# A change to a kernel

A Trainium2 kernel in raw Bass. Each change is traced through the code before it is run; then its result is given, and at the end why.

## The inputs

From the reference program:

~~~python
D_MODEL = 1024
BATCH = 1
SEQ = 256
DEPTH = 1
N_HEADS_A = 8
HEAD_DIM = 64
N_KV_GROUPS = 2
Q_PER_GROUP = N_HEADS_A // N_KV_GROUPS
D_ATTN = N_HEADS_A * HEAD_DIM
D_KV = N_KV_GROUPS * HEAD_DIM
CMP_BLOCK = 32
CMP_STRIDE = 16
CMP_HIDDEN = 256
SLC_BLOCK = 64
N_SELECT = 16
N_LOCAL = 2
WINDOW = 512
Q_CHUNK = 128
ATTN_SCALE = HEAD_DIM ** -0.5
NEG = -1e30
FORCE_SCORE = 1e4
D_RNN = D_MODEL
N_RNN_BLOCKS = 16
RNN_BLOCK = D_RNN // N_RNN_BLOCKS
CONV_WIDTH = 4
LRU_C = 8.0
D_FF = 4 * D_MODEL
EPS = 1e-6
IN_SIZES = (D_ATTN, D_KV, D_KV, D_KV, D_KV, D_KV, D_KV, N_HEADS_A * 3, D_RNN, D_RNN, D_MODEL, D_MODEL)
IN_SPLITS = tuple(int(v) for v in np.cumsum(IN_SIZES)[:-1])
D_IN = int(sum(IN_SIZES))
NA_HEADS = 8
NB_HEADS = 8
NB_KV_HEADS = 2
GRID_W = 64
NA_KH_MAX = 8
NA_KW = 16
WIN = 128
BLOCK = 128
ROPE_THETA = 10000.0
D_FF_2 = 2816
WIDTH_A = NA_HEADS * HEAD_DIM
WIDTH_BQ = NB_HEADS * HEAD_DIM
WIDTH_BKV = NB_KV_HEADS * HEAD_DIM
_drawn_inputs = setup_inputs
def setup_inputs(seed=0):
    out = dict(first_inputs(seed))
    for name, value in second_inputs(seed + 1).items():
        if name != "x":
            out[name + "_2"] = value
    return out
def setup_inputs(seed=0):
    import zlib
    import numpy as np
    out = dict(_drawn_inputs(seed))
    spreads = {}
    factors = {'norm1_w': 6.506,
     'cmp_pos_k': 8.0,
     'cmp_pos_v': 3.28,
     'conv_b': 3.733,
     'lru_b_a': 8.0,
     'lru_b_i': 8.0,
     'norm2_w': 2.992,
     'ffn1_norm_2': 6.591,
     'mix_norm_2': 8.0,
     'na_rpb_2': 6.469,
     'sink_logit_2': 8.0,
     'ffn2_norm_2': 7.382,
     'final_norm_2': 2.737}
    for name, (base, spread) in spreads.items():
        noise = np.random.default_rng([zlib.crc32(name.encode()), seed]).standard_normal(out[name].shape)
        drawn = base * np.exp(spread * noise) if base else spread * noise
        out[name] = __import__('jax').numpy.asarray(drawn.astype(out[name].dtype))
    for name, factor in factors.items():
        out[name] = (out[name] * factor).astype(out[name].dtype)
    return out
~~~

## The kernel

This version passes the check below. Parts that the changes do not touch are left out, as marked.

~~~python
from contextlib import ExitStack
import numpy as np
import concourse.bass as bass
from concourse import mybir
F32 = mybir.dt.float32
F32R = mybir.dt.float32r
ALU = mybir.AluOpType
ACT = mybir.ActivationFunctionType
AX_X = mybir.AxisListType.X
P = 128
T = 256
TT = T // P
D = 1024
KT = D // P
DH = 64
NH = 8
GR = 2
NC = 15
CH = 256
NPOS = 16
CW = 4
PW = 2048
R = 3
QSCALE = -(DH ** -0.5)
EPS = 1e-6
ROOT = D ** -0.5
BIG = 1e30
# ... lines 28 to 34 stand in the diff
ML_STEPS = 16
F1 = ML + 2 * ML_STEPS
# ... lines 37 to 45 left out
C_ID, C_MHALF, C_TRIU, C_ZERO, C_CAUS, C_PERM, C_CMP, C_VALID, C_NA, C_COS, C_SIN = (
# ... lines 47 to 52 left out
def constants():
# ... lines 54 to 59 left out
    for tt in range(TT):
# ... lines 61 to 72 left out
    half = DH // 2
# ... lines 74 to 78 left out
def build(nc, a, out):
    ctx = ExitStack()
    with ctx:
        def sb(name, shape, dt=F32):
            return ctx.enter_context(nc.sbuf_tensor(name, shape, dt))
        def sem(name):
            return ctx.enter_context(nc.semaphore(name))
        raw = sb("raw", [P, R, PW])
        wh = sb("wh", [P, R, PW], F32R)
        wl = sb("wl", [P, R, PW], F32R)
        actp = sb("actp", [P, 2, KT, T], F32R)
        acth, actl = actp[:, 0], actp[:, 1]
# ... lines 91 to 93 left out
        mrgl = sb("mrgl", [P, KT, T], F32R)
# ... lines 95 to 123 left out
        def carve(at, *shape):
            n = int(np.prod(shape))
            v = arena[:, at:at + n]
            names = "abcd"[:len(shape)]
            if len(shape) == 1:
                return v
            return v.rearrange("p (%s) -> p %s" % (" ".join(names), " ".join(names)),
                               **{k: s for k, s in zip(names, shape)})
        xrp = carve(0, KT, T + CW - 1)
        xc = carve(2080, KT, T)
        igx = carve(4128, KT, T)
        gru = carve(6176, KT, T)
        qT = carve(8224, 4, T)
# ... lines 137 to 143 stand in the diff
        atok = carve(14368, TT, NH * DH)
        flat = carve(4128, 2, NPOS * 2 * NC)
# ... lines 146 to 150 left out
        pcT = carve(8224, 4, P)
# ... lines 152 to 187 left out
        pair01 = ctx.enter_context(nc.psum_tensor("pair01", [P, 2, 512], F32))
        acc4 = ctx.enter_context(nc.psum_tensor("acc4", [P, 4, 512], F32))
        pair67 = ctx.enter_context(nc.psum_tensor("pair67", [P, 2, 512], F32))
        ps = [pair01[:, i, :] for i in range(2)] + [acc4[:, i, :] for i in range(4)] + [pair67[:, i, :] for i in range(2)]
        ident = cst[:, C_ID:C_ID + P]
# ... lines 193 to 207 left out
        nab_loaded = sem("nab_loaded")
        nab_ready = sem("nab_ready")
# ... lines 210 to 215 stand in the diff
        hi_ready = sem("hi_ready")
        lo_ready = sem("lo_ready")
        panel_done = sem("panel_done")
# ... lines 219 to 252 left out
        ks_evac = sem("ks_evac")
        kw_evac = sem("kw_evac")
        qst_hi = sem("qst_hi")
        qst_ready = sem("qst_ready")
        keys_ready = sem("keys_ready")
# ... lines 258 to 265 left out
        gates_ready = sem("gates_ready")
        hidt_ready = sem("hidt_ready")
# ... lines 268 to 274 stand in the diff
        sc_done = sem("sc_done")
        sc_read = sem("sc_read")
# ... lines 277 to 293 left out
        xr_evac = sem("xr_evac")
# ... lines 295 to 338 left out
        def pv(n, kt, dst):
            return dst[:, n % R, :].rearrange("p (k c) -> p k c", k=kt)
# ... lines 341 to 347 left out
        w_in, w_in2 = a["w_in"][0], a["w_in_2"][0]
        def up_src(w, col, width=256):
            return w[:, bass.ds(col, width)].rearrange("(k p) c -> p k c", p=P)
        def wide_src(w, u, col):
# ... lines 352 to 358 stand in the diff
        col2 = {}
        for u in range(2):
# ... lines 361 to 366 left out
        def _(sp):
            for tt in range(TT):
                sp.dma_start(xt[:, tt, :], a["x"][0, tt * P:(tt + 1) * P, :]).then_inc(x_loaded[tt], 16)
            sp.dma_start(cst[:, 0:C_FIRST], a["consts"][:, 0:C_FIRST]).then_inc(id_loaded, 16)
            sp.dma_start(vec[:, :], a["vectors"]).then_inc(vec_loaded, 16)
            def load(n, kt, src):
                if n >= R:
                    sp.wait_ge(lo_ready, n - R + 1)
                sp.dma_start(pv(n, kt, raw), src).then_inc(panel_loaded[n % R], 16)
            def load_in_loop(i, n, kt, src):
                sp.wait_ge(lo_ready, i * 6 + (n - R + 1))
                sp.dma_start(pv(n, kt, raw), src).then_inc(panel_loaded[n % R], 16)
# ... lines 379 to 388 left out
            for hf, loaded in enumerate((half_loaded, panel_loaded[0])):
                ks = slice(KT // 2 * hf, KT // 2 * (hf + 1))
                sp.dma_start(pv(0, KT, raw)[:, ks, :], up_src(w_in, col1[0])[:, ks, :]).then_inc(loaded, 16)
            for n in range(1, UPA):
                if n in CMPS:
                    name, u = ("cmp_k_w1", "cmp_v_w1")[CMPS.index(n) // 2], CMPS.index(n) % 2
                    load(n, KT, a[name][0, 1024 * u:1024 * (u + 1), :].rearrange("(k p) c -> p k c", p=P))
                elif n >= GB:
# ... lines 397 to 405 stand in the diff
            for u in range(4):
                load(UPR + u, 4, wide_src(a["w_up_rnn"][0], u, 0))
# ... lines 408 to 410 left out
            load(ML, KT, up_src(w1, 0))
            with sp.Fori(0, (ML_STEPS - 1) // 3) as i:
                for m in range(3):
                    n = ML + 1 + 2 * m
                    load_in_loop(i, n, KT, up_src(w1, i * 768 + 256 * (m + 1)))
# ... lines 416 to 430 left out
            for b in (0, 1, 3):
                tt, cs = half_row(b)
                sp.wait_ge(out_ready[b], 1)
                sp.dma_start(out[0, tt * P:(tt + 1) * P, cs], xs[:, tt, cs]).then_inc(stored, 16)
            sp.wait_ge(stored, 16 * 2 * TT)
        @block.gpsimd
        def _(pool):
# ... lines 438 to 446 left out
            def norm_root(r, weighted=False):
                for tt in range(TT):
                    t1, first, second = slice(tt, tt + 1), slice(2 * tt, 2 * tt + 1), slice(2 * tt + 1, 2 * tt + 2)
                    pool.wait_ge(ssq_ready, 4 * (r - 1) + order(r).index(2 * tt) + 1)
                    link(nc.gpsimd.tensor_scalar(part[:, t1], ssq[:, first], EPS, None, ALU.add))
                    pool.wait_ge(ssq_ready, 4 * (r - 1) + order(r).index(2 * tt + 1) + 1)
                    link(nc.gpsimd.tensor_tensor(var[:, t1], ssq[:, second], part[:, t1], ALU.add))
                    nc.gpsimd.tensor_tensor(rstd[:, t1], var[:, t1], mhalf[:, :], ALU.pow).then_inc(rstd_ready, 1)
                    if weighted:
                        pool.wait_ge(wsq_ready, order(r).index(2 * tt + 1) + 1)
# ... lines 457 to 472 left out
            for tt in range(TT):
                t1 = slice(tt, tt + 1)
                pool.wait_ge(left_squared, tt + 1)
                pool.wait_ge(right_squared, tt + 1)
# ... lines 477 to 483 stand in the diff
            pool.wait_ge(bd_zeroed, 1)
            for s, name in enumerate(("lru_w_a", "lru_w_i")):
                pairs = a[name][0].rearrange("(t e) i j -> e i t j", e=2)
                for e in range(2):
                    pool.dma_start(bd[DH * e:DH * (e + 1), :, s, DH * e:DH * (e + 1)], pairs[e]).then_inc(bd_loaded, 16)
# ... lines 489 to 495 left out
            pool.wait_ge(panel_done, ML)
# ... lines 497 to 502 left out
            for tt in range(TT):
                for i in range(4):
                    at = 4 * tt + i
                    for rr in range(2):
                        pool.wait_ge(panel_done, F1 + 3 + 2 * at + rr)
# ... lines 508 to 522 left out
            pool.wait_ge(panel_done, F2)
# ... lines 524 to 537 left out
        def own(odd):
            return slice(DH * odd, DH * odd + DH)
# ... lines 540 to 542 left out
        def head2(k):
            h = k % NH
            if k < NH:
                kh, kl = keys2(h // 4)
                return (qst[:, h, :], kh[:, h % 4, :], kl[:, h % 4, :],
                        [va[:, kt, DH * h:DH * (h + 1)] for kt in range(TT)])
            g = h // 4
            return (qst[:, h, :], mrgl[:, g, :], mrgl[:, GR + g, :],
                    [vbs[:, kt, g, :, :].rearrange("p s d -> p (s d)") for kt in range(TT)])
        def prob_of(k):
            return prob3 if k >= NH and k % 2 else prob2
# ... lines 554 to 559 stand in the diff
        UPR_BANKS = (LOW, LAST)
        GATE2_BANKS = (LAST, LOW)
        BR_BANKS = (LAST, LOW)
        MRG_BANKS = ((HIGH, LOW), ((2, 3), LAST))
        def places(slots):
            return {(QKV2 + at // 2, at % 2): k for k, at in enumerate(slots)}
# ... lines 566 to 571 left out
        def _(pe):
            def split(n):
                pe.wait_ge(lo_ready, n + 1)
            def three(out_, lh, ll, rh, rl, start, stop, **kw):
                nc.tensor.matmul(out_, lh, rh, start=start, stop=False, **kw)
                nc.tensor.matmul(out_, lh, rl, start=False, stop=False, **kw)
                return nc.tensor.matmul(out_, ll, rh, start=False, stop=stop, **kw)
            def feature_tile(n, kt, c, out_, ah, al):
                h, l = pv(n, kt, wh), pv(n, kt, wl)
                for k in range(kt):
                    last = three(out_, h[:, k, c * P:(c + 1) * P], l[:, k, c * P:(c + 1) * P],
                                 ah[:, k, :], al[:, k, :], k == 0, k == kt - 1)
                return last
# ... lines 585 to 616 left out
            def turn_part(j, b, ks):
                tt = b // 2
                src = xt if j else xs
                if j:
                    pe.wait_ge(x_summed, 4 * (j - 1) + BY_HALF.index(b) + 1)
# ... lines 622 to 631 left out
            def first_panel(n, outs, j):
# ... lines 633 to 658 left out
                last.then_inc(panel_done, 1)
# ... lines 660 to 707 left out
            def second_panel():
                h, l = pv(1, KT, wh), pv(1, KT, wl)
                pe.wait_ge(hi_ready, 2)
                for c in range(2):
                    cs, out_ = slice(c * P, (c + 1) * P), ps[1][:, c * T:(c + 1) * T]
# ... lines 713 to 724 left out
            def head_score(k):
                if k:
                    pe.wait_ge(masked, k)
                else:
                    pe.wait_ge(q_evac, 2)
                    pe.wait_ge(ks_evac, 1)
                    pe.wait_ge(kw_evac, 1)
                    pe.wait_ge(qst_ready, 2)
                    pe.wait_ge(keys_ready, 2)
# ... lines 734 to 752 left out
            def head_mix(k):
# ... lines 754 to 759 left out
                for e in range(2):
                    nc.tensor.matmul(ps[6][:, e * DH:(e + 1) * DH], probT[:, e * P:(e + 1) * P], vsw[:, 0, e, vs],
                                     start=True, stop=True)
                    for kt in range(TT):
                        c = (2 + 2 * e + kt) * P
                        m = nc.tensor.matmul(ps[6][:, (2 + e) * DH:(3 + e) * DH], probT[:, c:c + P], vsw[:, kt, e, vs],
                                             start=kt == 0, stop=kt == 1)
                m.then_inc(mixed, 1)
            def heads_between(n):
                if 0 <= n - HEADS - 3 < NH:
                    head_mix(n - HEADS - 3)
# ... lines 771 to 792 stand in the diff
                    pe.wait_ge(probT_ready, NH)
                elif n == GA + 2:
                    pe.wait_ge(gr_evac, 4)
                elif n == GB:
                    pe.wait_ge(ga_evac, 2)
                elif n == GB + 2:
                    pe.wait_ge(ga_evac, 4)
            opening_panel().then_inc(panel_done, 1)
            second_panel().then_inc(panel_done, 1)
            for n in range(KCVC, UPA):
                split(n)
                free_bank(n)
                if n in CMPS:
                    s, u = CMPS.index(n) // 2, CMPS.index(n) % 2
                    if n == CMPS[0]:
                        pe.wait_ge(flatl_ready, 1)
                    h, l = pv(n, KT, wh), pv(n, KT, wl)
                    for k in range(KT):
                        at = (u * KT + k) * 4 * NC
                        both = flat2[s][:, at:at + 4 * NC]
                        out_ = ps[7][0:4 * NC, s * CH:(s + 1) * CH]
                        nc.tensor.matmul(out_, both, h[:, k, :], start=u == 0 and k == 0, stop=False)
# ... lines 815 to 830 stand in the diff
                        m = nc.tensor.matmul(ps[5][0:48, 0:T], gw2[:, k, :], actl[:, k, :], start=False, stop=k == KT - 1)
                    m.then_inc(gates_done, 1)
# ... lines 833 to 843 stand in the diff
                        m = nc.tensor.matmul(ps[5][:, tt * 24:(tt + 1) * 24], gatT[:, tt * P:(tt + 1) * P],
                                             cst[0:48, C_TWOG:C_TWOG + 24], start=True, stop=True)
# ... lines 846 to 908 left out
            for u in range(2):
# ... lines 910 to 912 left out
                token_panel(UPA + u, UPA_BANKS[u], midh, midl, 0, True, True).then_inc(panel_done, 1)
            pe.wait_ge(rnnl_ready, 2)
            for u in range(4):
# ... lines 916 to 920 left out
                token_panel(UPR + u, UPR_BANKS[u // 2], acth, actl, 4 * (u % 2), u % 2 == 0, u % 2 == 1).then_inc(panel_done, 1)
# ... lines 922 to 924 left out
            def project(n0, e, sg):
                for u in range(4):
                    split(n0 + u)
                    pe.wait_ge(mrgl_ready, 4 * e + max(u + 1, 2))
                    down(n0 + u, 2 * u, mrgh, mrgl, u == 0, u == 3,
                         (1, 4)[e] if u == 3 else None).then_inc(panel_done, 1)
# ... lines 931 to 935 left out
            def ffn_up(n, pair, summed=None, between=None):
# ... lines 937 to 940 left out
                m.then_inc(panel_done, 1)
            ffn_first(ML, FIRST2, 1)
            def mlp_steps(i):
                for m in range(3):
                    n = ML + 1 + 2 * m
                    pe.wait_ge(lo_ready, i * 6 + (n + 1))
                    first = m == 0 and type(i) is int
                    ffn_up(n, pair01, None if first else i * 6 + (2 * m + 1))
                    pe.wait_ge(lo_ready, i * 6 + (n + 2))
# ... lines 950 to 952 left out
                    down(n + 1, 2 * m, midh, midl, first, False).then_inc(panel_done, 1)
# ... lines 954 to 958 left out
            down(F1 - 1, 2 * ((ML_STEPS - 1) % 3), midh, midl, False, True, 2).then_inc(panel_done, 1)
# ... lines 960 to 965 left out
            def swiglu(n0, f0, j):
# ... lines 967 to 969 left out
                def steps(i, opens=False, closes=None):
                    for m in range(2):
                        n = n0 + 2 + 3 * m
                        for b, (read, r0) in enumerate(((ff_gate, f0 - F1_F), (ff_prod, f0))):
                            pe.wait_ge(lo_ready, i * 6 + (n + b + 1))
# ... lines 975 to 979 left out
                        pe.wait_ge(lo_ready, i * 6 + (n + 3))
# ... lines 981 to 984 left out
                        down(n + 2, 2 * m, midh, midl, first, False, closes=closes if m else None).then_inc(panel_done, 1)
# ... lines 986 to 993 left out
                down(n, 2 * ((FF_STEPS - 1) % 2), midh, midl, False, True,
                     3 if n0 == F1 else None).then_inc(panel_done, 1)
            swiglu(F1, F1_F, 2)
            def score2(k):
# ... lines 998 to 1004 left out
                for tt in range(TT):
                    out_, s = ps[2][:, tt * T:(tt + 1) * T], q[:, tt * P:(tt + 1) * P]
# ... lines 1007 to 1064 left out
            for n in range(QKV2 + 1, BR):
                split(n)
                free_bank2(n)
                if n in col2:
                    for c in range(2):
                        m = feature_tile(n, KT, c, ps[n % 2][:, c * T:(c + 1) * T], acth, actl)
                        if c == 1:
                            m.then_inc(panel_done, 1)
# ... lines 1073 to 1075 left out
                else:
                    u = (n - (VA2 if n < GA2 else GA2)) % 4
                    token_panel(n, GATE2_BANKS[u // 2], acth, actl, 4 * (u % 2), u % 2 == 0, u % 2 == 1,
                                lambda: heads2(n, 0)).then_inc(panel_done, 1)
# ... lines 1080 to 1093 left out
            for u in range(2):
                for br, (ah, al) in enumerate(((midh, midl), (acth, actl))):
# ... lines 1096 to 1101 left out
                    token_panel(BR + 2 * u + br, BR_BANKS[br], ah, al, 0, True, True).then_inc(panel_done, 1)
# ... lines 1103 to 1107 left out
        def _(act):
            ac = [0]
            def link(ins):
                ac[0] += 1
                ins.then_inc(act_chain, 1)
# ... lines 1113 to 1118 stand in the diff
            def hi_in_loop(i, n):
                if n < END:
                    act.wait_ge(panel_loaded[n % R], i * 32 + 16 * (n // R + 1))
                    act.wait_ge(panel_done, i * 6 + (n - R + 1))
                    nc.scalar.activation(wh[:, n % R, :], raw[:, n % R, :], ACT.Copy).then_inc(hi_ready, 1)
            def weighted_sum(r, b):
                tt, cs = half_row(b)
                act.wait_ge(y_ready, order(r).index(b) + 1)
                nc.scalar.activation(sqy[:, tt, cs], xs[:, tt, cs], ACT.Square, scale=ROOT,
                                     accum_out=wsq[:, b:b + 1]).then_inc(wsq_ready, 1)
            def square_sum(r, weighted=False, apart=False, halves=range(2 * TT)):
                for b in halves:
                    tt, cs = half_row(b)
                    act.wait_ge(x_summed, 4 * (r - 1) + order(r).index(b) + 1)
# ... lines 1133 to 1136 left out
            def norm_hi(j, v, ks=range(KT)):
# ... lines 1138 to 1141 left out
                for k in ks:
                    act.wait_ge(xs_turned, 4 * j + k // 2 + 1)
                    nc.scalar.activation(acth[:, k, :], ps[TURNED[k // 2]][:, (k % 2) * T:(k % 2 + 1) * T],
                                         ACT.Copy, scale=norm_col(j, v, k)).then_inc(acth_ready, 1)
# ... lines 1146 to 1155 left out
            for tt in range(TT):
                act.wait_ge(rstd_ready, tt + 1)
                nc.scalar.activation(xs[:, tt, 0:512], xt[:, tt, 0:512], ACT.Copy, scale=rstd[:, tt:tt + 1]).then_inc(xs_left, 1)
            norm_hi(0, V_N1, range(KT // 2))
            act.wait_ge(panel_loaded[0], 16)
            nc.scalar.activation(wh[:, 0, PW // 2:PW], raw[:, 0, PW // 2:PW], ACT.Copy).then_inc(hi_ready, 1)
# ... lines 1162 to 1165 left out
            def done(n):
                act.wait_ge(panel_done, n + 1)
            def queries_hi(src, u):
# ... lines 1169 to 1179 stand in the diff
                for i, (c0, c1) in enumerate(((0, P), (P, 2 * P), (2 * P, 4 * P), (4 * P, 6 * P))):
                    m = nc.scalar.activation(prob[:, c0:c1], prob[:, c0:c1], ACT.Exp, scale=-1.0,
# ... lines 1182 to 1197 left out
            def head_copy(k):
# ... lines 1199 to 1201 left out
                nc.scalar.activation(probT[:, :], acc4[:, 2:4, :].rearrange("p b c -> p (b c)")[:, 0:768],
                                     ACT.Copy).then_inc(probT_ready, 1)
            def merge_hi(e, u):
                act.wait_ge(mrg_turned, 2 * e + u + 1)
                for i in range(2):
                    nc.scalar.activation(mrgh[:, 4 * u + 2 * i:4 * u + 2 * i + 2, :].rearrange("p a t -> p (a t)"),
                                         ps[MRG_BANKS[e][u][i]][:, :], ACT.Copy, scale=0.5).then_inc(mrgh_ready, 1)
            for n in range(ML):
                if n in (UPR + 3, WO + 1):
                    merge_hi(0, int(n == WO + 1))
                if n in (Q + 1, Q + 2):
                    u = n - Q - 1
                    done(n - 1)
                    bank = FIRST2 if u == 0 else ps[1][:, :].rearrange("p (a t) -> p a t", t=T)
                    nc.scalar.activation(qT[:, 2 * u:2 * u + 2, :], bank, ACT.Copy, scale=QSCALE).then_inc(q_evac, 1)
# ... lines 1217 to 1225 stand in the diff
                hi(n + 2)
                if n == CONV + 2:
                    lru_gates(0)
                k = n - HEADS - 1
# ... lines 1230 to 1233 left out
                if n == Q + 2:
# ... lines 1235 to 1237 left out
                    nc.scalar.activation(gw2[:, :, 0:24], gwr[:, :, :], ACT.Copy).then_inc(gw_hi, 1)
                if n == KCVC + 1:
# ... lines 1240 to 1253 stand in the diff
                    nc.scalar.activation(gates[:, :, :, :].rearrange("p t h b -> p (t h b)"), ps[5][:, 0:48], ACT.Tanh,
                                         scale=0.5).then_inc(gates_act, 1)
                if n == CHAIN:
                    done(CHAIN - 1)
                    nc.scalar.activation(hidt[0:4 * NC, :], ps[7][0:4 * NC, :], ACT.Copy).then_inc(hidt_ready, 1)
# ... lines 1259 to 1261 left out
                                         ACT.Gelu_apprx_tanh).then_inc(hid_ready, 1)
                if n - 1 in XRS:
# ... lines 1264 to 1270 stand in the diff
                if GRP < n <= GRP + 4:
                    u = n - GRP - 1
                    done(n - 1)
                    nc.scalar.activation(gru[:, 2 * u:2 * u + 2, :].rearrange("p a t -> p (a t)"), ps[(n - 1) % 2][:, :],
                                         ACT.Copy).then_inc(gr_evac, 1)
                for g0, sg, ev in ((GA, sga, ga_evac), (GB, sgb, gb_evac)):
                    if n in (g0 + 2, g0 + 4):
                        u = (n - g0) // 2 - 1
                        done(n - 1)
                        if g0 == GB and u == 0:
                            act.wait_ge(lru_done, KT)
                        for tt in range(TT):
                            nc.scalar.activation(sg[:, tt, 512 * u:512 * (u + 1)], ps[GATE_BANKS[u][tt]][:, :],
                                                 ACT.Tanh, scale=0.5).then_inc(ev, 1)
# ... lines 1285 to 1294 left out
                if n == GB + 2:
                    act.wait_ge(atok_turned, 1)
                    nc.scalar.activation(midh[:, 0:4, :].rearrange("p k t -> p (k t)"),
                                         pair67[:, :, :].rearrange("p b c -> p (b c)"), ACT.Copy).then_inc(midh_ready, 1)
                if n == UPA:
                    done(UPA - 1)
                    for hf in range(2):
                        act.wait_ge(rnn_ready, hf + 1)
                        nc.scalar.activation(acth[:, 4 * hf:4 * hf + 4, :], gru[:, 4 * hf:4 * hf + 4, :],
                                             ACT.Copy).then_inc(rnnh_ready, 1)
# ... lines 1305 to 1313 left out
            with act.Fori(0, (ML_STEPS - 1) // 3) as i:
                for m in range(3):
                    n = ML + 1 + 2 * m
                    act.wait_ge(panel_done, i * 6 + (n + 1))
# ... lines 1318 to 1322 left out
            def first_gate(n0):
                done(n0)
                nc.scalar.activation(ffr, pair01[:, :, 0:T], ACT.Copy).then_inc(gate_copied, 1)
            def swiglu(n0, f0):
# ... lines 1327 to 1337 left out
                def two_steps(i, last):
                    for m in range(2):
                        n = n0 + 2 + 3 * m
                        act.wait_ge(panel_done, i * 6 + (n + 1))
# ... lines 1342 to 1345 left out
                        act.wait_ge(panel_done, i * 6 + (n + 2))
# ... lines 1347 to 1362 left out
            def copy2(k):
# ... lines 1364 to 1366 left out
                nc.scalar.activation(to, ps[3][:, :], ACT.Copy).then_inc(probT_ready, 1)
            def low_rows(k):
                act.wait_ge(mixed, NH + k + 1)
                act.wait_ge(normed, NH + k)
                nc.scalar.activation(ylow[0:DH, :], ps[4][DH:2 * DH, 0:T], ACT.Copy).then_inc(ylow_ready, 1)
# ... lines 1372 to 1395 left out
            def out_hi(dst, i, bank, count):
                act.wait_ge(atok_turned, count)
                nc.scalar.activation(dst[:, 2 * i:2 * i + 2, :].rearrange("p k t -> p (k t)"), ps[bank][:, :],
                                     ACT.Copy).then_inc(midh_ready, 1)
            def gates2(n):
                for g0, sg, ev in ((GA2, sga2, ga_evac), (GB2, sgb2, gb_evac)):
                    if n in (g0 + 2, g0 + 4):
# ... lines 1403 to 1409 left out
                        for tt in range(TT):
                            nc.scalar.activation(sg[:, tt, 512 * u:512 * (u + 1)], ps[GATE2_BANKS[u][tt]][:, :], ACT.Tanh,
                                                 scale=hrstd[:, tt:tt + 1]).then_inc(ev, 1)
            for n in range(QKV2, F2):
# ... lines 1414 to 1416 left out
                if n == BR:
                    done(BR - 1)
                    for i in range(2):
                        act.wait_ge(normed, 2 * NH + 4 * i + 4)
                        nc.scalar.activation(acth[:, 2 * i:2 * i + 2, :], ybT[:, 2 * i:2 * i + 2, :], ACT.Copy).then_inc(midh_ready, 1)
# ... lines 1422 to 1424 left out
                if n - 1 in KA2:
                    u = KA2.index(n - 1)
                    act.wait_ge(ka_evac, u + 1)
                    for odd in range(2):
                        for half in range(2):
                            nc.scalar.activation(parity(keys2(u)[0][own(half)], 0, odd), kaT[own(odd), 2 * u:2 * u + 2, :],
                                                 ACT.Copy).then_inc(kst_hi, 1)
# ... lines 1432 to 1462 left out
                if n == QB + 1:
                    act.wait_ge(vb_turned, 1)
                    nc.scalar.activation(vbs[:, :, :, 0, :], ps[OUT_A][:, 0:T].rearrange("p (k g d) -> p k g d", k=TT, g=GR),
                                         ACT.Copy).then_inc(vbh_ready, 1)
# ... lines 1467 to 1480 left out
            def result(b, ys):
# ... lines 1482 to 1487 left out
                nc.scalar.activation(xs[:, tt, cs], xs[:, tt, cs], ACT.Copy, scale=rstd[:, tt:tt + 1]).then_inc(out_ready[b], 1)
# ... lines 1489 to 1500 left out
        def _(dve):
# ... lines 1502 to 1506 left out
            def lo(n):
                dve.wait_ge(hi_ready, n + 1)
                nc.vector.tensor_tensor(wl[:, n % R, :], raw[:, n % R, :], wh[:, n % R, :].bitcast(F32),
                                        ALU.subtract).then_inc(lo_ready, 1)
            def lo_in_loop(i, n):
                dve.wait_ge(hi_ready, i * 6 + (n + 1))
                nc.vector.tensor_tensor(wl[:, n % R, :], raw[:, n % R, :], wh[:, n % R, :].bitcast(F32),
                                        ALU.subtract).then_inc(lo_ready, 1)
# ... lines 1515 to 1531 left out
            def done(n):
                dve.wait_ge(panel_done, n + 1)
# ... lines 1534 to 1539 left out
            for tt in range(TT):
                dve.wait_ge(rstd_ready, tt + 1)
                nc.vector.tensor_scalar(xs[:, tt, 512:D], xt[:, tt, 512:D], rstd[:, tt:tt + 1], None, ALU.mult).then_inc(xs_right, 1)
                if tt == 0:
                    dve.wait_ge(half_loaded, 16)
                    nc.vector.tensor_copy(wh[:, 0, 0:PW // 2], raw[:, 0, 0:PW // 2]).then_inc(half_hi, 1)
# ... lines 1546 to 1553 left out
            nc.vector.tensor_tensor(wl[:, 0, PW // 2:PW], raw[:, 0, PW // 2:PW], wh[:, 0, PW // 2:PW].bitcast(F32),
                                    ALU.subtract).then_inc(lo_ready, 1)
# ... lines 1556 to 1576 left out
            def masked_min(out_, scores, mask, o, i, start=3e38):
                return nc.vector.tensor_tensor_reduce(out=out_, in0=scores, in1=mask, scale=1.0, scalar=start,
                                                      op0=ALU.add, op1=ALU.min, accum_out=nmax[:, o, i:i + 1])
            def queries_lo(src, u, at):
                dve.wait_ge(qst_hi, at)
                for odd in range(2):
                    m = nc.vector.tensor_tensor(parity(qst[own(1 - odd)], u, odd), src[own(odd), 2 * u:2 * u + 2, :],
                                                parity(qst[own(odd)], u, odd).bitcast(F32), ALU.subtract)
                m.then_inc(qst_ready, 1)
            def keys_lo(b, e):
                dve.wait_ge((ks_evac, kw_evac)[e], 1)
                for g in range(GR):
                    for half in range(2):
                        m = nc.vector.tensor_tensor(mrgl[own(half), 4 + 2 * g + e, :], b[own(g), 0:T],
                                                    mrgl[own(g), 2 * g + e, :].bitcast(F32), ALU.subtract)
# ... lines 1592 to 1599 stand in the diff
                for e in range(2):
                    masked_min(prob[:, e * P:(e + 1) * P], ps[2][:, e * P:(e + 1) * P], cst[:, C_CAUS:C_CAUS + P], o, e)
# ... lines 1602 to 1621 left out
            def conv(t):
                dve.wait_ge(xr_evac, t // 2 + 1)
# ... lines 1624 to 1650 left out
            def merge_tok_lo(e, u):
                for i in range(2):
                    at = 4 * u + 2 * i
                    dve.wait_ge(mrgh_ready, 4 * e + 2 * u + i + 1)
# ... lines 1655 to 1661 stand in the diff
                if n == KCVC + 1:
                    done(KCVC)
                    for s in range(2):
                        for l in range(2):
                            for g in range(GR):
                                first = ps[KCVC % 2][DH * g:DH * (g + 1), s * T + l:s * T + l + 1]
                                win = bass.AP(first.tensor, first.offset, [first.ap[0], [2, NPOS], [16, NC]])
                                dst = flat[DH * l:DH * (l + 1), s, :].rearrange("p (j g n) -> p j g n", g=GR, n=NC)[:, :, g, :]
                                pos = vec[DH * l:DH * (l + 1), V_PK + NPOS * s:V_PK + NPOS * (s + 1)]
                                m = nc.vector.tensor_tensor(dst, win, pos.unsqueeze(2).broadcast_to([DH, NPOS, NC]), ALU.add)
# ... lines 1672 to 1679 left out
                if n in (UPA + 1, UPA + 2):
                    done(n - 1)
                    for tt in range(TT):
                        gate_tok_a(sga, n - UPA - 1, tt, ps[UPA_BANKS[n - UPA - 1][tt]][:, :])
                if n in (UPR + 2, UPR + 4):
                    u = (n - UPR) // 2 - 1
                    done(n - 1)
                    if u == 0:
                        dve.wait_ge(upa_evac, 4)
                    for tt in range(TT):
# ... lines 1690 to 1699 stand in the diff
                if n == Q:
                    queries_lo(qT, 0, 1)
# ... lines 1702 to 1704 left out
                if n == KCVC + 1:
                    dve.wait_ge(gw_hi, 1)
                    nc.vector.tensor_tensor(gw2[:, :, 24:48], gwr[:, :, :], gw2[:, :, 0:24].bitcast(F32), ALU.subtract).then_inc(gw_lo, 1)
                if n == KCVC + 1:
                    for s in range(2):
# ... lines 1710 to 1716 stand in the diff
                    flat_gates = gates[:, :, :, :].rearrange("p t h b -> p (t h b)")
                    nc.vector.tensor_scalar(flat_gates, flat_gates, 0.5, 0.5, ALU.mult, ALU.add).then_inc(gates_ready, 1)
                    dve.wait_ge(gates_ready, 1)
                    dve.wait_ge(padded, 1)
                if n == CHAIN + 2:
                    dve.wait_ge(ckv_done, 1)
                    link(nc.vector.memset(vblk[:, :, :, :], 0.0))
                    for half in range(2):
                        nc.vector.tensor_copy(kcd[DH * half:DH * (half + 1), :, NC * half:NC * (half + 1)],
# ... lines 1726 to 1968 left out
            for n in range(QKV2, F2):
# ... lines 1970 to 1972 left out
                if n - 1 in (*QA2, QB, QB + 1):
                    done(n - 1)
                    dst, ev, u = ((qaT, qa_evac, QA2.index(n - 1)) if n - 1 < QB else (qbT, qb_evac, n - 1 - QB))
                    nc.vector.scalar_tensor_tensor(dst[:, 2 * u:2 * u + 2, :], bank, QSCALE, bc2, ALU.mult,
                                                   ALU.mult).then_inc(ev, 1)
                if n - 1 in KA2:
# ... lines 1979 to 1983 left out
                    for odd in range(2):
                        for half in range(2):
                            dve.wait_ge(kst_hi, 4 * u + 2 * odd + (1 + odd if half == 0 else 2))
# ... lines 1987 to 2006 left out
                if n == BR:
                    for i in range(2):
                        dve.wait_ge(midh_ready, 3 + i + 1)
                        nc.vector.tensor_tensor(actl[:, 2 * i:2 * i + 2, :], ybT[:, 2 * i:2 * i + 2, :],
                                                acth[:, 2 * i:2 * i + 2, :].bitcast(F32), ALU.subtract).then_inc(midl_ready, 1)
# ... lines 2012 to 2100 left out
~~~

## The check

Each version is built for the chip and then run in the instruction-level simulator with its race detector on. The run must end, and the outputs must be finite and agree with the reference within bounds. A version can fail by a data race, a semaphore race, a deadlock, NaN or inf, wrong values, a read of memory that it has not written, or a refusal by the build. The simulator fills memory that was never written with NaN and refuses most reads of bytes that still belong to an earlier tile. The race detector takes semaphore waits and drains, with what follows from them, as order. Queue order serves between TensorE's matmuls and transposes, except in the row-tile case below; on another engine it does not order a compute instruction's write after an earlier compute instruction's read, whatever the distance. It also counts as data races, when nothing orders them, two engines on one PSUM bank and 32-partition quadrant, reads included; two matmuls from different row tiles of one tiling mode into one bank and quadrant; and two Pool instructions in which different Q7 cores both read or both write the same 16 partitions, the cores being counted from each operand's start partition. A wait on an engine's compute instruction covers its earlier compute instructions. Most reads of SBUF or PSUM bytes last written under another tensor's name are refused, padding included.

## Change 1, to the kernel above

~~~diff
--- before.py
+++ after.py
@@ -28,7 +28,7 @@
 GS = 32
 WARM = 9
 RING = 4
-Q, KCVC, KSVS, KWVW, HEADS, GRP, GA, GB = 0, 2, 3, 4, 5, 13, 17, 21
+Q, KCVC, KSKW, VSVW, HEADS, GRP, GA, GB = 0, 2, 3, 4, 5, 13, 17, 21
 XRS, CMPS = (5, 7, 9, 11), (6, 8, 10, 12)
 CONV, CHAIN = 12, 13
 UPA, UPR, WO, ML = 25, 27, 31, 35
@@ -137,7 +137,6 @@
         vsw = carve(10272, TT, 2, P)
         probs = [carve(10784, 768), carve(9248, 768)]
         probT = carve(11552, 768)
-        vT = carve(9248, 2, T)
         sga = carve(10272, TT, D)
         bd = carve(12320, KT, 2, P)
         sgb = carve(12320, TT, D)
@@ -210,6 +209,7 @@
         sink_ready = sem("sink_ready")
         padded = sem("padded")
         panel_loaded = [sem(f"panel_loaded{s}") for s in range(R)]
+        piece_loaded = [sem(f"piece_loaded{s}") for s in range(2)]
         half_loaded = sem("half_loaded")
         half_hi = sem("half_hi")
         half_lo = sem("half_lo")
@@ -268,7 +268,6 @@
         hid_turned = sem("hid_turned")
         hid_ready = sem("hid_ready")
         gates_turned = sem("gates_turned")
-        v_turned = sem("v_turned")
         v_ready = sem("v_ready")
         ckv_done = sem("ckv_done")
         ckv_ready = sem("ckv_ready")
@@ -352,7 +351,7 @@
             return w[bass.ds(512 * (u % 2), 512), bass.ds(col + 512 * (u // 2), 512)].rearrange("(k p) c -> p k c", p=P)
         def down_src(w, row):
             return w[bass.ds(row, 256), :].rearrange("(k p) c -> p k c", p=P)
-        col1 = {Q: 0, Q + 1: 256, KCVC: 512, KSVS: 768, KWVW: 1024}
+        col1 = {Q: 0, Q + 1: 256, KCVC: 512}
         for u in range(4):
             col1[XRS[u]] = 1304 + 256 * u
             col1[GRP + u] = 2328 + 256 * u
@@ -397,9 +396,14 @@
                     load(n, 4, wide_src(w_in, n - GB, 4376))
                 elif n >= GA:
                     load(n, 4, wide_src(w_in, n - GA, 3352))
+                elif n in (KSKW, VSVW):
+                    kv = up_src(w_in, 768, 512).rearrange("p k (e s c) -> p k e s c", e=2, s=2)[:, :, :, n - KSKW, :]
+                    sp.wait_ge(lo_ready, n - R + 1)
+                    for e, loaded in enumerate((piece_loaded[n - KSKW], panel_loaded[n % R])):
+                        sp.dma_start(pv(n, KT, raw)[:, :, e * P:(e + 1) * P], kv[:, :, e, :]).then_inc(loaded, 16)
                 else:
                     load(n, KT, up_src(w_in, col1[n]))
-                if n == KWVW:
+                if n == VSVW:
                     sp.dma_start(cst[:, C_FIRST:], a["consts"][:, C_FIRST:]).then_inc(cst_loaded, 16)
             for u in range(2):
                 load(UPA + u, 4, up_src(a["w_up_attn"][0], 512 * u, 512))
@@ -477,7 +481,7 @@
                 link(nc.gpsimd.tensor_tensor(var[:, t1], ssq[:, 2 * tt:2 * tt + 1], ssq[:, 2 * tt + 1:2 * tt + 2], ALU.add))
                 nc.gpsimd.tensor_tensor(rstd[:, t1], var[:, t1], mhalf[:, :], ALU.pow).then_inc(rstd_ready, 1)
             pool.dma_start(gwr[:, :, :], w_in[:, 1280:1304].rearrange("(k p) c -> p k c", p=P)).then_inc(gw_loaded, 16)
-            pool.wait_ge(panel_done, KWVW + 1)
+            pool.wait_ge(panel_done, VSVW + 1)
             for s, name in enumerate(("cmp_k_w2", "cmp_v_w2")):
                 pool.dma_start(cw2[:, s, :, :], a[name][0].rearrange("(c p) d -> p c d", p=P)).then_inc(small_loaded, 16)
             pool.dma_start(nsink[:, :], a["sink_logit_2"][0:1, :].broadcast_to([P, NH])).then_inc(small_loaded, 16)
@@ -554,6 +558,7 @@
         def spread_to(j):
             return ps[TURNED[0]][:, 0:T] if j == 3 else ps[3][:, 0:T]
         OUT_A = 5
+        KEY_BANKS = (KSKW % 2, 2)
         LOW, HIGH, LAST = (0, 1), (4, 5), (6, 7)
         GATE_BANKS = (HIGH, LOW)
         UPA_BANKS = (LAST, HIGH)
@@ -771,22 +776,20 @@
                 if 0 <= n - HEADS - 2 < NH:
                     head_turn(n - HEADS - 2)
             def bank1(n):
-                return ps[1 - XRS.index(n) % 2] if n in XRS else ps[n % 2]
+                return ps[XRS.index(n) % 2] if n in XRS else ps[n % 2]
             def free_bank(n):
-                if n in (KCVC, KSVS):
+                if n in (KCVC, KSKW):
                     pe.wait_ge(q_evac, n - 1)
-                elif n == KWVW:
+                elif n == XRS[0]:
                     pe.wait_ge(flat_ready, 2)
-                elif n == XRS[0]:
+                elif n == XRS[1]:
                     pe.wait_ge(ks_evac, 1)
-                    pe.wait_ge(keys_ready, 1)
-                elif n == XRS[1]:
                     pe.wait_ge(kw_evac, 1)
                     pe.wait_ge(keys_ready, 2)
                 elif n in XRS:
                     pe.wait_ge(xr_evac, XRS.index(n) - 1)
                 elif n in (GRP, GRP + 1):
-                    pe.wait_ge(xr_evac, n - GRP + 3)
+                    pe.wait_ge(xr_evac, 4)
                 elif n in (GRP + 2, GRP + 3):
                     pe.wait_ge(gr_evac, n - GRP - 1)
                 elif n == GA:
@@ -815,16 +818,23 @@
                         m = nc.tensor.matmul(out_, both, l[:, k, :], start=False, stop=u == 1 and k == KT - 1)
                         if k == KT // 2 - 1:
                             heads_between(n)
+                elif n == VSVW:
+                    h, l = pv(n, KT, wh), pv(n, KT, wl)
+                    for tt in range(TT):
+                        for k in range(KT):
+                            m = three(ps[6][:, tt * T:(tt + 1) * T], acth[:, k, tt * P:(tt + 1) * P],
+                                      actl[:, k, tt * P:(tt + 1) * P], h[:, k, :], l[:, k, :], k == 0, k == KT - 1)
                 elif n >= GA:
                     u = (n - GA) % 4
                     m = token_panel(n, GATE_BANKS[u // 2], acth, actl, 4 * (u % 2), u % 2 == 0, u % 2 == 1)
                 else:
                     for c in range(2):
-                        m = feature_tile(n, KT, c, bank1(n)[:, c * T:(c + 1) * T], acth, actl)
+                        out_ = ps[KEY_BANKS[c]][:, 0:T] if n == KSKW else bank1(n)[:, c * T:(c + 1) * T]
+                        m = feature_tile(n, KT, c, out_, acth, actl)
                         if c == 0:
                             heads_between(n)
                 m.then_inc(panel_done, 1)
-                if n == KWVW:
+                if n == VSVW:
                     pe.wait_ge(gw_lo, 1)
                     for k in range(KT):
                         nc.tensor.matmul(ps[5][0:48, 0:T], gw2[:, k, :], acth[:, k, :], start=k == 0, stop=False)
@@ -833,11 +843,6 @@
                 if HEADS <= n < HEADS + NH:
                     head_score(n - HEADS)
                 if n == HEADS:
-                    for e in range(2):
-                        for tt in range(TT):
-                            m = nc.tensor.transpose(ps[6][:, (2 * tt + e) * P:(2 * tt + e + 1) * P],
-                                                    vT[:, e, tt * P:(tt + 1) * P], ident)
-                    m.then_inc(v_turned, 1)
                     pe.wait_ge(gates_copied, 1)
                     pe.wait_ge(cst_loaded, 16)
                     for tt in range(TT):
@@ -1113,6 +1118,8 @@
                 act.wait_ge(act_chain, ac[0])
             def hi(n):
                 act.wait_ge(panel_loaded[n % R], 16 * (n // R + 1))
+                if n in (KSKW, VSVW):
+                    act.wait_ge(piece_loaded[n - KSKW], 16)
                 if n >= R:
                     act.wait_ge(panel_done, n - R + 1)
                 nc.scalar.activation(wh[:, n % R, :], raw[:, n % R, :], ACT.Copy).then_inc(hi_ready, 1)
@@ -1169,11 +1176,12 @@
                 for odd in range(2):
                     m = nc.scalar.activation(parity(qst[own(odd)], u, odd), src[own(odd), 2 * u:2 * u + 2, :], ACT.Copy)
                 m.then_inc(qst_hi, 1)
-            def keys_values(b, e, ev):
+            def keys_hi(b, e, ev):
                 for g in range(GR):
                     for half in range(2):
-                        nc.scalar.activation(mrgl[DH * half:DH * (half + 1), 2 * g + e, :], b[DH * g:DH * (g + 1), 0:T], ACT.Copy)
-                nc.scalar.activation(vT[:, e, :], b[:, T:2 * T], ACT.Copy).then_inc(ev, 1)
+                        m = nc.scalar.activation(mrgl[DH * half:DH * (half + 1), 2 * g + e, :],
+                                                 b[DH * g:DH * (g + 1), 0:T], ACT.Copy)
+                m.then_inc(ev, 1)
             def head_exp(k):
                 act.wait_ge(masked, k + 1)
                 o, prob = k % RING, probs[k % 2]
@@ -1217,9 +1225,8 @@
                     if u == 0:
                         act.wait_ge(q_evac, 1)
                         queries_hi(qT, 0)
-                if n == KWVW + 1:
-                    done(KWVW)
-                    keys_values(ps[KWVW % 2], 1, kw_evac)
+                if n == VSVW + 1:
+                    keys_hi(ps[KEY_BANKS[1]], 1, kw_evac)
                 if n == CHAIN + 6:
                     act.wait_ge(pc_turned, 1)
                     nc.scalar.activation(pcT[:, :, :].rearrange("p a q -> p (a q)"), ps[7][:, :], ACT.Copy).then_inc(pcT_ready, 1)
@@ -1240,14 +1247,14 @@
                     act.wait_ge(flat_ready, 2)
                     for s in range(2):
                         nc.scalar.activation(flat_part(s, 0), flat_in(s), ACT.Copy).then_inc(flath_ready, 1)
-                if n == KSVS + 1:
-                    done(KSVS)
-                    keys_values(ps[KSVS % 2], 0, ks_evac)
-                if n == KWVW + 1:
+                if n == KSKW + 1:
+                    done(KSKW)
+                    keys_hi(ps[KEY_BANKS[0]], 0, ks_evac)
+                if n == VSVW + 1:
                     act.wait_ge(gates_done, 1)
                     nc.scalar.activation(gatT[:, :], ps[5][0:48, 0:T], ACT.Copy).then_inc(gates_copied, 1)
                 if n == HEADS + 1:
-                    act.wait_ge(v_turned, 1)
+                    done(VSVW)
                     nc.scalar.activation(vsw[:, :, :, :].rearrange("p t e c -> p (t e c)"), ps[6][:, :],
                                          ACT.Copy).then_inc(v_ready, 1)
                     act.wait_ge(gates_turned, 1)
@@ -1264,7 +1271,7 @@
                     u = XRS.index(n - 1)
                     done(n - 1)
                     nc.scalar.activation(xrp[:, 2 * u:2 * u + 2, CW - 1:CW - 1 + T],
-                                         ps[1 - u % 2][:, :].rearrange("p (a t) -> p a t", a=2), ACT.Copy).then_inc(xr_evac, 1)
+                                         ps[u % 2][:, :].rearrange("p (a t) -> p a t", a=2), ACT.Copy).then_inc(xr_evac, 1)
                 if n == CHAIN + 5:
                     act.wait_ge(sc_shifted, 1)
                     nc.scalar.activation(pc[:, :, :, 0:NC], pc[:, :, :, 0:NC], ACT.Exp, scale=-1.0).then_inc(sc_exped, 1)
@@ -1592,8 +1599,6 @@
                 m.then_inc(keys_ready, 1)
             def head_mask(k):
                 dve.wait_ge(scored, k + 1)
-                if k == 1:
-                    dve.wait_ge(v_turned, 1)
                 if k > 1:
                     dve.wait_ge(turned, k - 1)
                 o, prob = k % RING, probs[k % 2]
@@ -1655,7 +1660,7 @@
                     nc.vector.scalar_tensor_tensor(mrgl[:, at:at + 2, :].rearrange("p a t -> p (a t)"), ps[MRG_BANKS[e][u][i]][:, :], 0.5,
                                                    mrgh[:, at:at + 2, :].rearrange("p a t -> p (a t)").bitcast(F32),
                                                    ALU.mult, ALU.subtract).then_inc(mrgl_ready, 1)
-            split_at = {KCVC: [], KSVS: [KWVW], KWVW: [], KWVW + 1: [KWVW + 2, KWVW + 3]}
+            split_at = {KCVC: [], KSKW: [VSVW], VSVW: [], VSVW + 1: [VSVW + 2, VSVW + 3]}
             for n in range(ML):
                 if n == HEADS:
                     dve.wait_ge(cst_loaded, 16)
@@ -1690,10 +1695,10 @@
                         gate_tok_b(sga, sgb, u, tt, ps[UPR_BANKS[u][tt]][:, :], 0)
                 if n in (UPR + 3, WO + 1):
                     merge_tok_lo(0, int(n == WO + 1))
-                if n == KSVS + 1:
-                    keys_lo(ps[KSVS % 2], 0)
-                if n == KWVW + 1:
-                    keys_lo(ps[KWVW % 2], 1)
+                if n == KSKW + 1:
+                    keys_lo(ps[KEY_BANKS[0]], 0)
+                if n == VSVW + 1:
+                    keys_lo(ps[KEY_BANKS[1]], 1)
                 for m in split_at.get(n, [n + 2]):
                     if m <= ML:
                         lo(m)
@@ -1710,7 +1715,7 @@
                         dve.wait_ge(flath_ready, s + 1)
                         m = nc.vector.tensor_tensor(flat_part(s, 1), flat_in(s), flat_part(s, 0).bitcast(F32), ALU.subtract)
                     m.then_inc(flatl_ready, 1)
-                    lo(KWVW + 1)
+                    lo(VSVW + 1)
                     queries_lo(qT, 1, 2)
                 if n == HEADS + 1:
                     dve.wait_ge(gates_act, 1)
~~~

### Trace

1. Hunks in order.
- Constants: KSVS, KWVW (3, 4) become KSKW, VSVW.
- `vT = carve(9248, 2, T)` goes.
- `piece_loaded[2]` is added and `v_turned` goes.
- `col1` loses its entries for 3 and 4.
- SP: panels 3 and 4 are loaded in two DMAs each.
- Pool: a renamed constant in one wait.
- `KEY_BANKS = (1, 2)` is added.
- PE: `bank1` swaps banks 0/1 for XRS; `free_bank` waits move; panel 4 becomes token-major into ps[6]; panel 3 splits over ps[1] and ps[2]; the v transposes go.
- ACT: `hi` waits on the pieces; `keys_hi` replaces `keys_values`; `done(VSVW)` replaces the `v_turned` wait; XRS is evacuated from `ps[u % 2]`.
- DVE: `head_mask(1)` loses the `v_turned` wait; `keys_lo` reads the new banks; `split_at` is renamed.

2. Columns. IN_SIZES puts the queries at 0:512, the compressed pair at 512 and 640, then 128-wide blocks at 768, 896, 1024 and 1152, with gates at 1280. The view `(e s c)`, e=2, s=2 over 768:1280 gives c=128. With s=0 it picks 768 and 1024 (both keys); with s=1 it picks 896 and 1152 (both values). The destination `pv(n, KT, raw)[:, :, e * P:(e + 1) * P]` is [128, 8, 128], and so is `kv[:, :, e, :]`. Shapes and contents agree.

3. Load counts. Panel 3 uses slot 0. `panel_loaded[0]` has 16 from panel 0's second half and gains 16 from the e=1 DMA, so `hi(3)` waits 32. Panel 4 in slot 1 likewise waits 32. The e=0 DMA goes to `piece_loaded[n - KSKW]`, used once, waited at 16. Can one piece be missed? Completion is not FIFO per issuing engine, as the Trainium skill's DMA page states, but the two pieces have separate semaphores and `hi` waits for both. `lo` waits `hi_ready`. The refill waits `lo_ready` 1 and 2, as `load` does for n=3, 4. Nothing is left open in the loads.

4. Panel 3 on PE. `free_bank(3)` waits `q_evac` 2, so ps[1] (panel Q+1) and FIRST2 are evacuated. c=0 writes `ps[1][:, 0:T]`, c=1 `ps[2][:, 0:T]`, both feature-major, 128 features by 256 tokens. Does ps[2] still have an earlier reader? The opening lines that name TURNED and FIRST2 are left out; the query reads are covered by `q_evac`, and the panels' use of acth/actl requires the reads that made them to be complete. No printed earlier reader remains. `heads_between(3)` does nothing, since 3-5-2 is negative.

5. Keys on ACT and DVE. At ACT n=4: `done(KSKW)`, then `keys_hi(ps[1], 0, ks_evac)`. At n=5: `keys_hi(ps[2], 1, kw_evac)` with no `done` of its own; `done(KSKW)` came one trip earlier and both tiles belong to panel 3, so the wait there covers ps[2]. DVE's `keys_lo` waits `ks_evac` or `kw_evac` before reading the same bank, so ACT and DVE never share it. PE meanwhile writes ps[6] and ps[5]. The next writer of ps[2] printed as such is score work; `head_score(0)` waits `kw_evac` and `keys_ready` 2, so the evacuation ends first.

6. Panel 4. lhsT is `acth[:, k, tt*P:(tt+1)*P]` (128 tokens), rhs `h[:, k, :]` (256 columns), so each output is [128, 256] at `ps[6][:, tt*T:(tt+1)*T]`. The three products are hi·hi, hi·lo, lo·hi, in the order `three` takes them. Two groups share a bank: the second start clears bits, not data, by the Trainium skill's PSUM page, and the first group is already closed. Layout is tt*256 + e*128 + c, exactly `p (t e c)` of vsw, and equal to the old transposes' (2*tt+e)*P. Operands are F32R in SBUF and the output is fp32 in one bank.

7. ps[6] readers. ACT at n=6 does `done(VSVW)` (panel_done ≥ 5) and copies ps[6] to vsw, then increments `v_ready`. PE's next printed write to ps[6] is `head_mix(0)` at n=8; its opening waits are left out, but that function reads vsw, a dependence the change does not alter. `gates_turned` is still waited separately for ps[5].

8. Removed `v_turned` in `head_mask(1)`. It guarded `probs[1]` (9248 to 10016) against transposes still reading vT (9248 to 9760). vT no longer exists; qT ends at 9248 and vsw begins at 10272. `scored` ≥ 2 still orders DVE after PE. The guard had no remaining purpose.

9. XRS banks. Panel 5→ps[0], 7→ps[1], 9→ps[0], 11→ps[1]; ACT reads `ps[u % 2]`, the same.
- Panel 5 waits `flat_ready` 2, the evacuation of KCVC from ps[0].
- Panel 7 waits both key evacuations and `keys_ready` 2, freeing ps[1].
- Panels 9 and 11 wait `xr_evac` 1 and 2, which free ps[0] and ps[1].
- GRP=13 writes ps[1], last used by panel 11, and needs the fourth evacuation: the wait is 4.
- Panel 14 writes ps[0], needs 3, waits 4.
- Panels 15 and 16 wait `gr_evac` 1 and 2.

10. Can the stronger wait at 13 hang? The fourth `xr_evac` is issued in ACT trip 12, after `hi(14)`, which needs panel_done 12, and after head work with k=6. `head_exp(6)` needs scores issued by PE at n=11. The lines that say which head is copied in that trip are left out. A copy of head 5 needs `head_turn(5)`, inside PE panel 12, before the wait; a copy of head 6 would need PE panel 13. The printed helpers form a one-trip stagger (`head_turn` at n-7, `head_mix` at n-8), in which a copy one head behind fits. No printed line shows a cycle.

11. Early progress. PE panel 5 needs `flat_ready` from DVE trip 3. `gw_lo` also comes from DVE trip 3, while ACT's `gates_done` wait in trip 5 follows `keys_hi` for ps[2]; that needs only panel 3. `head_score(0)` then waits `keys_ready` 2 from DVE trip 5, whose `cst_loaded` is issued after panel 4's load. `split_at` keeps the numbers 4 and [6, 7], and `lo(VSVW + 1)` is still `lo(5)`. Every panel is split once.

12. Weighing. The riskiest new access is ACT's read of ps[2] without a fresh `done`, closed by `done(KSKW)` in the preceding trip. The tighter wait at panel 13 is the second risk, with unseen copy order. No printed line leads to a failure; the forecast is a pass.

Verdict before the run: it passes the check (chance of passing: 87 in 100).

### Result

The version passed the check. It also gave the right result on a Trainium2 chip.

## Why change 1 passed

A near version failed with a data race:

~~~text
PsumBankConflict: PSUM bank conflict (core 0): DVE READ(pair01) and the earlier Activation READ(pair01) both use PSUM bank 1, partitions 0-31, and nothing orders them: the earlier instruction is Activation instruction #35 and engine DVE is only synchronized with Activation instructions through #33.
Prior Instruction I-5399 : ACT Activation out=[dt.float32r@mrgl_set+131328:[[2048, 64], [1, 256]]] in=[dt.float32@pair01_set+768:[[1024, 64], [1, 256]], 0, 1, 0] func=ActivationFunctionType.Copy 
[cut]
~~~

From that version to this one (the hunks that bear on the fault; 3 others are left out):

~~~diff
--- before.py
+++ after.py
@@ -559,4 +559,5 @@
             return ps[TURNED[0]][:, 0:T] if j == 3 else ps[3][:, 0:T]
         OUT_A = 5
+        KEY_BANKS = (KSKW % 2, 2)
         LOW, HIGH, LAST = (0, 1), (4, 5), (6, 7)
         GATE_BANKS = (HIGH, LOW)
@@ -829,5 +830,6 @@
                 else:
                     for c in range(2):
-                        m = feature_tile(n, KT, c, bank1(n)[:, c * T:(c + 1) * T], acth, actl)
+                        out_ = ps[KEY_BANKS[c]][:, 0:T] if n == KSKW else bank1(n)[:, c * T:(c + 1) * T]
+                        m = feature_tile(n, KT, c, out_, acth, actl)
                         if c == 0:
                             heads_between(n)
@@ -1179,5 +1181,5 @@
                     for half in range(2):
                         m = nc.scalar.activation(mrgl[DH * half:DH * (half + 1), 2 * g + e, :],
-                                                 b[DH * g:DH * (g + 1), e * T:(e + 1) * T], ACT.Copy)
+                                                 b[DH * g:DH * (g + 1), 0:T], ACT.Copy)
                 m.then_inc(ev, 1)
             def head_exp(k):
@@ -1225,5 +1227,5 @@
                         queries_hi(qT, 0)
                 if n == VSVW + 1:
-                    keys_hi(ps[KSKW % 2], 1, kw_evac)
+                    keys_hi(ps[KEY_BANKS[1]], 1, kw_evac)
                 if n == CHAIN + 6:
                     act.wait_ge(pc_turned, 1)
@@ -1248,5 +1250,5 @@
                 if n == KSKW + 1:
                     done(KSKW)
-                    keys_hi(ps[KSKW % 2], 0, ks_evac)
+                    keys_hi(ps[KEY_BANKS[0]], 0, ks_evac)
                 if n == VSVW + 1:
                     act.wait_ge(gates_done, 1)
@@ -1593,5 +1595,5 @@
                 for g in range(GR):
                     for half in range(2):
-                        m = nc.vector.tensor_tensor(mrgl[own(half), 4 + 2 * g + e, :], b[own(g), e * T:(e + 1) * T],
+                        m = nc.vector.tensor_tensor(mrgl[own(half), 4 + 2 * g + e, :], b[own(g), 0:T],
                                                     mrgl[own(g), 2 * g + e, :].bitcast(F32), ALU.subtract)
                 m.then_inc(keys_ready, 1)
@@ -1695,7 +1697,7 @@
                     merge_tok_lo(0, int(n == WO + 1))
                 if n == KSKW + 1:
-                    keys_lo(ps[KSKW % 2], 0)
+                    keys_lo(ps[KEY_BANKS[0]], 0)
                 if n == VSVW + 1:
-                    keys_lo(ps[KSKW % 2], 1)
+                    keys_lo(ps[KEY_BANKS[1]], 1)
                 for m in split_at.get(n, [n + 2]):
                     if m <= ML:
~~~

The easiest place to break was the two key tiles of panel KSKW. ACT copies tile 0, increments `ks_evac` and goes straight to tile 1. DVE's `keys_lo` for tile 0 waits only for `ks_evac`, so it may read while ACT reads tile 1.

That is safe here because `KEY_BANKS = (KSKW % 2, 2)` puts the tiles in banks 1 and 2, and the PE, ACT and DVE lines all follow it.

The near version kept both tiles in `ps[KSKW % 2]`, at columns `e * T:(e + 1) * T`. In its message, `pair01_set+768` is bank 1, column 256. Output offset 131328 is 64·2048 + 256, so the Activation instruction #35 is `keys_hi` with e=1, g=0, half=1. Counting back over the printed order, #33 is the last copy of tile 0, which carries `ks_evac`. The DVE reader, cut from the message, is likely `keys_lo` of tile 0.

The rule is in the check's text and the Trainium skill's PSUM page: two engines on one bank and quadrant collide, reads included, even at disjoint columns. The page measured ScalarE and VectorE reads colliding on trn2; the near version on a chip is not run.

The trace in hindsight. The forecast was right. Step 5 decided it: it places tile 0 in ps[1] and tile 1 in ps[2] and ties each `keys_lo` to its own evacuation. It does not spell out the overlap of `keys_lo` for tile 0 with `keys_hi` for tile 1, which the separate banks make harmless.



Step 12 ranked the missing `done` on ps[2] as the riskiest access, while the near run shows the shared bank was the nearer danger. Steps 4, 7 and 10 leaned on left-out lines: the earlier users of ps[2], the opening waits of `head_mix`, and which head ACT copies in trip 12. The pass settles those for the checker.

To carry over. When one matmul panel's two halves are evacuated in turn by ACT and read again by DVE, check whether DVE's read of the first half can overlap ACT's read of the second. If only the first half's semaphore orders them, halves that share a partition quadrant need separate PSUM banks, since disjoint columns do not help.
